# A change to a kernel

A Trainium2 kernel in raw Bass. Each change is traced through the code before it is run; then its result is given, and at the end why.

## The inputs

From the reference program:

~~~python
D_MODEL = 1024
BATCH = 1
SEQ = 2048
DEPTH = 2
DEC_BATCH = 8
DEC_SEQ = 1
PAST_LEN = 512
PAGE_SIZE = 128
N_A = DEPTH // 2
N_B = DEPTH - N_A
H_A = 4
DK_A = D_MODEL // 2 // H_A
DV_A = D_MODEL // H_A
DK_TOT = H_A * DK_A
DV_TOT = H_A * DV_A
GATE_RANK = 16
GATE_TAU = 16.0
GLA_CHUNK = 64
GLA_IN = 2 * DK_TOT + 2 * DV_TOT + GATE_RANK
HD_B = 64
H_B = D_MODEL // HD_B
D_B = H_B * HD_B
KV_OUT = 2 * D_B + H_B
Q_BLOCK = 128
EPS = 1e-6
kernel_name = "yoco_gla_fox_decoder_step"
_drawn_inputs = setup_inputs
def setup_inputs(seed: int = 0) -> dict:
    key = jax.random.key(seed)
    ks = jax.random.split(key, 32)
    f32 = jnp.float32
    n_pages = PAST_LEN // PAGE_SIZE
    used = DEC_BATCH * n_pages
    n_pool = used + (used + 3) // 4
    nrm = lambda k, shape, s: jax.random.normal(k, shape, f32) * s
    page_table = jax.random.permutation(ks[0], n_pool)[:used].reshape(DEC_BATCH, n_pages).astype(jnp.int32)
    return {
        "x_prompt": nrm(ks[1], (BATCH, SEQ, D_MODEL), 1.0),
        "x_sample": nrm(ks[2], (DEC_BATCH, DEC_SEQ, D_MODEL), 1.0),
        "c_prompt": nrm(ks[3], (BATCH, D_MODEL), 1.0),
        "c_sample": nrm(ks[4], (DEC_BATCH, D_MODEL), 1.0),
        "state_gla": nrm(ks[5], (N_A, DEC_BATCH, H_A, DK_A, DV_A), 1.0),
        "cache_k": nrm(ks[6], (n_pool, PAGE_SIZE, H_B, HD_B), 1.0),
        "cache_v": nrm(ks[7], (n_pool, PAGE_SIZE, H_B, HD_B), 1.0),
        "cache_logf": jax.nn.log_sigmoid(3.5 + nrm(ks[8], (n_pool, PAGE_SIZE, H_B), 1.5)),
        "page_table": page_table,
        "ada_w": nrm(ks[9], (DEPTH, D_MODEL, 3 * D_MODEL), 0.5 * D_MODEL ** -0.5),
        "ada_b": nrm(ks[10], (DEPTH, 3 * D_MODEL), 0.02),
        "gla_w_in": nrm(ks[11], (N_A, D_MODEL, GLA_IN), D_MODEL ** -0.5),
        "gla_w_g2": nrm(ks[12], (N_A, GATE_RANK, DK_TOT), GATE_RANK ** -0.5),
        "gla_b_g": nrm(ks[13], (N_A, DK_TOT), 0.1),
        "gla_onorm": 1.0 + nrm(ks[14], (N_A, DV_A), 0.02),
        "gla_w_out": nrm(ks[15], (N_A, DV_TOT, D_MODEL), DV_TOT ** -0.5),
        "kv_ada_w": nrm(ks[16], (D_MODEL, 2 * D_MODEL), 0.5 * D_MODEL ** -0.5),
        "kv_ada_b": nrm(ks[17], (2 * D_MODEL,), 0.02),
        "w_kv": nrm(ks[18], (D_MODEL, KV_OUT), D_MODEL ** -0.5),
        "b_f": jax.random.uniform(ks[19], (H_B,), f32, 1.0, 6.0),
        "k_norm": 1.0 + nrm(ks[20], (HD_B,), 0.02),
        "fox_w_in": nrm(ks[21], (N_B, D_MODEL, 2 * D_B), D_MODEL ** -0.5),
        "q_norm": 1.0 + nrm(ks[22], (N_B, HD_B), 0.02),
        "fox_w_out": nrm(ks[23], (N_B, D_B, D_MODEL), D_B ** -0.5),
    }
def setup_inputs(seed=0):
    import zlib
    import numpy as np
    out = dict(_drawn_inputs(seed))
    spreads = {}
    factors = {'cache_logf': 3.871, 'gla_onorm': 8.0, 'k_norm': 2.93, 'q_norm': 8.0}
    for name, (base, spread) in spreads.items():
        noise = np.random.default_rng([zlib.crc32(name.encode()), seed]).standard_normal(out[name].shape)
        drawn = base * np.exp(spread * noise) if base else spread * noise
        out[name] = __import__('jax').numpy.asarray(drawn.astype(out[name].dtype))
    for name, factor in factors.items():
        out[name] = (out[name] * factor).astype(out[name].dtype)
    return out
~~~

## The kernel

This version passes the check below. Parts that the changes do not touch are left out, as marked.

~~~python
from contextlib import ExitStack
import concourse.bass as bass
from concourse import mybir
P = 128
NB = 512
F32 = mybir.dt.float32
F32R = mybir.dt.float32r
BF16 = mybir.dt.bfloat16
I32 = mybir.dt.int32
ALU = mybir.AluOpType
ACT = mybir.ActivationFunctionType
AX = mybir.AxisListType
ds = bass.ds
# ... lines 14 to 22 left out
    g.ident = g.keep("ident", [P, P], F32)
    g.ident16 = g.keep("ident16", [P, P], BF16)
    g.eps = g.keep("eps", [P, 1], F32)
    g.one = g.keep("one", [P, 1], F32)
# ... lines 27 to 45 left out
def modulation_phase(nc, g):
    D, K, NC = g.D, g.K, g.NS + 1
# ... lines 48 to 55 left out
    with ExitStack() as st:
        sb = lambda n, s, d=F32: st.enter_context(nc.sbuf_tensor(n, s, d))
# ... lines 58 to 75 left out
        with nc.Block() as block:
            @block.sync
            def _(sp):
# ... lines 79 to 88 left out
                at = 0
# ... lines 90 to 207 left out
def projection_phase(nc, g, name, x_rows, x_sample, shift_block, scale_block, plan, loads=(), gate=None):
    D, K, T, NT, NS, NC = g.D, g.K, g.T, g.NT, g.NS, g.NS + 1
    HD = g.HD
    UB = NT + 1
    ROUNDS = NT // LINES
    NG = T // NB
# ... lines 214 to 220 left out
    with ExitStack() as st:
        sb = lambda n, s, d=F32: st.enter_context(nc.sbuf_tensor(f"{name}_{n}", s, d))
        sem = lambda n: g.sem(f"{name}_{n}")
# ... lines 224 to 357 left out
        with nc.Block() as block:
# ... lines 359 to 678 left out
            def _(pool):
# ... lines 680 to 695 left out
                pool.tensor_tensor(hs_lo[:, :, 0:NS], f_tile[0][:, 0:K * NS].rearrange("p (k c) -> p k c", c=NS),
                                   hs_hi[:, :, 0:NS].bitcast(F32), ALU.subtract).then_inc(lo_done, 1)
# ... lines 698 to 714 left out
def split_output_weight(act, dve, w_raw, w_hi, w_lo, w_loaded, hi_done, ready, K, row_scale=None, scaled=None):
# ... lines 716 to 722 left out
    if dve is not None:
        if row_scale is not None:
            dve.wait_ge(w_loaded, 16)
            for k in range(K):
                dve.tensor_scalar(w_raw[:, k, :], w_raw[:, k, :], row_scale[k], None, ALU.mult).then_inc(scaled, 1)
# ... lines 728 to 731 left out
def gla_phase(nc, g):
    D, K, NT, NS, HA, DV = g.D, g.K, g.NT, g.NS, g.HA, g.DV
    Q4, HALF = P // 4, P // 2
    NC = NS + 1
    with ExitStack() as st:
        sb = lambda n, s, d=F32: st.enter_context(nc.sbuf_tensor(f"gl_{n}", s, d))
        sem = lambda n: g.sem(f"gl_{n}")
# ... lines 739 to 752 left out
        S = sb("S", [P, HA, DV])
# ... lines 754 to 789 left out
        with nc.Block() as block:
            @block.sync
            def _(sp):
# ... lines 793 to 799 left out
                def load_sg(c):
                    sp.dma_start(sg[:, :], g.sg_gla[ds(c * P, P), :]).then_inc(sg_loaded, 16)
                def load_v(c):
                    sp.dma_start(v[:, :], g.v_gla[ds(c * P, P), :]).then_inc(v_loaded, 16)
                def store_x1(c):
                    sp.dma_start(g.x1[ds(c * P, P), :], y[:, :]).then_inc(x1_stored, 16)
                def step(c, first, last):
# ... lines 807 to 815 left out
                    sp.dma_start(x[:, :], g.i.x_prompt[0, ds(c * P, P), :]).then_inc(x_loaded, 16)
# ... lines 817 to 824 left out
                sp.dma_start(gate[:, :], g.mods[0:1, G0:G0 + D].broadcast_to([P, D])).then_inc(gate_loaded, 16)
# ... lines 826 to 833 left out
                def load_s(s):
# ... lines 835 to 838 left out
                    sp.dma_start(v_all[u], g.v_gla_s[s:s + 1, :].broadcast_to([P, HA * DV])).then_inc(v_all_loaded[u], 16)
# ... lines 840 to 853 left out
            def _(pe):
                def attend(c):
                    pe.wait_ge(att_in_ready, c + 1)
                    for hh in range(HA):
                        a = ps_att[:, hh * P:(hh + 1) * P]
                        pe.matmul(a, k_far[:, hh, :], q_far[:, hh, :], start=True, stop=False, skip_group_check=True)
                        for i in range(2):
                            lo = slice(2 * i * Q4, (2 * i + 1) * Q4)
                            hi = slice((2 * i + 1) * Q4, (2 * i + 2) * Q4)
# ... lines 863 to 933 left out
            def _(act):
# ... lines 935 to 952 left out
                def norm_scale(c, rows=P):
# ... lines 954 to 958 left out
                    act.activation(ln_ms[0:rows, :], stats[0:rows, :], ACT.Ln, scale=1.0 / DV,
                                   bias=g.eps[0:rows, :]).then_inc(stat_chain, 1)
# ... lines 961 to 987 left out
            def _(dve):
# ... lines 989 to 1015 left out
                def mask(c):
                    dve.wait_ge(att_full, c + 1)
                    dve.tensor_tensor(att[:, :, :], ps_att[:, :].rearrange("p (h c) -> p h c", c=P),
                                      g.keep_le[:, :].unsqueeze(1).broadcast_to([P, HA, P]), ALU.mult).then_inc(att_ready, 1)
# ... lines 1020 to 1033 left out
                def low(c):
                    for a in range(2):
                        dve.wait_ge(oT_hi_done, 2 * c + a + 1)
                        dve.tensor_tensor(oT_lo[:, 4 * a:4 * a + 4, :], ps_oT[a], oT_hi[:, 4 * a:4 * a + 4, :].bitcast(F32),
                                          ALU.subtract).then_inc(oT_lo_done, 1)
                def finish(c, x_tile, gate_tile, y_tile, rows=P):
# ... lines 1040 to 1046 left out
                    dve.tensor_tensor(y_tile[0:rows, :], y_tile[0:rows, :], x_tile[0:rows, :], ALU.add).then_inc(y_done, 1)
# ... lines 1048 to 1080 left out
                for s in range(NS):
# ... lines 1082 to 1087 left out
                    for hh in range(HA):
                        cols, at = slice(hh * DV, (hh + 1) * DV), hh * NS + s
# ... lines 1090 to 1092 left out
                    for hh in range(HA):
                        cols, at = slice(hh * DV, (hh + 1) * DV), hh * NS + s
# ... lines 1095 to 1100 left out
                dve.tensor_tensor(oT_lo[:, :, 0:NS], g.bank[4][:, 0:K * NS].rearrange("p (k c) -> p k c", c=NS),
                                  oT_hi[:, :, 0:NS].bitcast(F32), ALU.subtract).then_inc(oT_lo_done, 2)
# ... lines 1103 to 1115 left out
def fox_projections(nc, g):
    with ExitStack() as st:
# ... lines 1118 to 1121 left out
        projection_phase(nc, g, "fox", g.x1, g.x1_s, g.mod_fox, g.mod_fox + g.K, plan,
                         [(norm, g.i.q_norm[0:1, :].broadcast_to([P, g.HD]))])
def attention_phase(nc, g):
    T, NT, HD, HB, NG = g.T, g.NT, g.HD, g.HB, g.T // NB
    R = NB // P
    exp_units = [(G, i) for G in range(NG) for i in range(R * G + R)]
    UN = len(exp_units)
    units_to = lambda G: R * (G + 1) * (G + 2) // 2
    PAIRS = HB // 2
    PG = g.PAGES
# ... lines 1132 to 1140 stand in the diff
                  21: (NEXT, "turn", 2, 0), 23: (NEXT, "m_row", 0, 0), 25: (NEXT, "turn", 2, 1),
                  26: (OWN, "sum", 2, 0), 28: (OWN, "spread", 2, 0), 30: (NEXT, "m_row", 1, 0),
                  32: (NEXT, "turn", 3, 0), 35: (NEXT, "turn", 3, 1), UN: (NEXT, "m_row", 2, 0)}
    def slots_with(*whose):
        slots, n_turn = [[] for _ in range(UN + 1)], 0
        for e, (who, (kind, a, b)) in max_slots:
            if who in whose:
                slots[e].append((who, kind, a, b, e + AHEAD - (UN if who == NEXT else 0)))
                if e + 1 == len(max_slots) or (a, b) in ((R * G + R - 1, G) for G in range(NG)):
# ... lines 1150 to 1156 left out
    for f in [("turn", 0, 0), ("turn", 0, 1), ("turn", 1, 0)] + ahead[0:2] + [("turn", 1, 1)] + ahead[2:4] + \
            [("m_max", 0, 0), ("turn", 2, 0)] + ahead[4:6] + [("m_row", 0, 0)] + ahead[6:8] + [("turn", 2, 1)] + ahead[8:12] + \
            [("m_max", 1, 0), ("turn", 3, 0)] + ahead[12:15] + [("m_row", 1, 0)] + ahead[15:18] + [("turn", 3, 1)] + \
            ahead[18:24] + [("m_max", 2, 0), ("m_row", 2, 0)]:
        first_slots.append((OWN,) + f + ((n_max if f[0] == "max" else FIRST),))
        n_max += f[0] == "max"
        FIRST += f[0] in ("turn", "m_row")
    start_slots, AT_START = slots_with(OWN, NEXT)
    mid_slots, EACH = slots_with(LAST, OWN, NEXT)
    end_slots, _ = slots_with(LAST, OWN)
# ... lines 1167 to 1172 stand in the diff
        sem = lambda n: g.sem(f"at_{n}")
        rows = [sb(f"{n}_rows", [P, NT, P]) for n in "qk"]
# ... lines 1175 to 1181 stand in the diff
        p_sum = [sb(f"p_sum{s}", [P, 2, NB]) for s in range(2)]
# ... lines 1183 to 1189 stand in the diff
        table = sb("table", [1, g.NS * PG], I32)
        half = [slice(0, HD), slice(HD, P)]
        lf, F, in_tile = v[0][0:HB, :, :], v[1][0:HB, :, :], hi[1][1][0:HB, :].bitcast(F32).rearrange("p (t c) -> p t c", c=P)
        f_parts = hi[0][1][0:HB, :], lo[0][1][0:HB, :]
        totals, tile_ones = sb("totals", [HB, NT]), sb("tile_ones", [HB, NT])
        logf_turned, logf_kept, sums_made, sums_stored = sem("logf_turned"), sem("logf_kept"), sem("sums_made"), sem("sums_stored")
        sum_masks = sem("sum_masks")
# ... lines 1197 to 1202 stand in the diff
        st_full, p_ready, p_used, p_added = sem("st_full"), sem("p_ready"), sem("p_used"), sem("p_added")
        o_copied, spread_ready = sem("o_copied"), sem("spread_ready")
        o_stored = [sem(f"o_stored{s}") for s in range(2)]
        table_loaded, lf_loaded = sem("table_loaded"), sem("lf_loaded")
# ... lines 1207 to 1210 left out
        pair_of = lambda b: bank(b, 2).rearrange("p (a c) -> p a c", a=2)
        bank_st, bank_max, bank_o, bank_turn = (0, 2), 4, bank(6), bank(7)
# ... lines 1213 to 1238 left out
            with eng.Fori(0, PAIRS // 2 - 1) as j:
                step(j, 1)
                step(j + 1, 0)
            step(PAIRS // 2 - 1, 1)
# ... lines 1243 to 1251 stand in the diff
        with nc.Block() as block:
            @block.sync
            def _(sp):
                def load_rows(j, u):
                    for tile, src in zip(rows, (g.q_fox, g.k_rows)):
                        sp.dma_start(tile[:, :, :], src.rearrange("(t p) n -> p t n", p=P)[:, :, ds((2 * j + u) * P, P)])\
                            .then_inc(rows_loaded, 16)
                def load_v(j, u):
                    sp.dma_start(v[u][:, :, :], g.v_rows.rearrange("(t p) n -> p t n", p=P)
                                 [:, :, ds((2 * j + u) * P, P)]).then_inc(v_loaded[u], 16)
                def load_f(j, u):
# ... lines 1263 to 1268 stand in the diff
                def filler(j, u, base, kind, G, b, n):
                    if kind != "m_row":
                        return
                    sp.wait_ge(turn_used, base + n + 1 + 1)
                    for a in range(2):
                        for row, src in ((0, m_hi), (1, m_lo)):
                            at = a * HD + row
                            sp.dma_start(more[0][u][at:at + 1, G * NB:(G + 1) * NB].bitcast(F32)
                                         .rearrange("a (r c) -> a r c", c=P), src[a * R:(a + 1) * R, :].bitcast(F32))\
# ... lines 1278 to 1284 stand in the diff
                    sp.dma_start(g.lf_pages[:, w, ds((2 * j + u) * HB, HB)],
                                 g.i.cache_logf[ds(number, 1)].rearrange("a s h -> (a s) h")).then_inc(lf_loaded, 16)
                    sp.wait_ge(page_done, PG * (2 * j + u) + w + 1)
                    sp.dma_start(page[w % 2][:, :], g.i.cache_k[ds(number, 1)].rearrange("a s h d -> (a s) (h d)"))\
                        .then_inc(page_loaded[w % 2], 16)
                def step(j, u):
                    is_more = not is_last(j, u)
                    if is_more:
                        nxt = following(j, u)
                        sp.wait_ge(turn_full, before(j, u))
                        load_rows(*nxt)
                        sp.wait_ge(max_full, UN * (2 * j + u) + AHEAD + 1)
                        if is_first(j, u):
                            sp.wait_ge(cleared, len(clears))
                        load_f(*nxt)
                        load_v(*nxt)
# ... lines 1301 to 1306 stand in the diff
                            elif kind != "sum":
                                filler(*whose(who, j, u), before(j, u), kind, a, b, n)
                        if e in (page_at[1], page_at[3]):
                            load_page(j, u, 2 + (e == page_at[3]))
                        if is_more and e in (page_at[5], page_at[7]):
                            load_page(*nxt, (e == page_at[7]) * 1)
                sp.dma_start(table[:, :], g.i.page_table.rearrange("(a b) n -> a (b n)", a=1)).then_inc(table_loaded, 16)
                load_rows(0, 0)
                load_q_sample(0, 0)
                sp.wait_ge(sums_made, 5)
                load_v(0, 0)
# ... lines 1318 to 1324 stand in the diff
                    filler(0, 0, 0, kind, a, b, n)
                sp.wait_ge(table_loaded, 16)
                load_page(0, 0, 0)
                load_page(0, 0, 1)
                run_steps(sp, step)
                for who, kind, a, b, n in tail_slots:
                    if kind == "spread":
                        store_o(PAIRS // 2 - 1, 1, AFTER, a, n)
                sp.wait_ge(lf_loaded, 16 * g.NS * PG)
                for s in range(2):
                    sp.wait_ge(o_stored[s], 16 * (PAIRS * NG // 2 + 1))
            @block.tensor
            def _(pe):
# ... lines 1338 to 1341 left out
                def two_heads(bank_at, cols, left, right, l_cols, r_cols, first, last):
                    for a in range(2):
                        mm = pe.matmul(bank(bank_at + a)[:, cols], left[half[a], l_cols], right[half[a], r_cols],
                                       start=first, stop=last, skip_group_check=True)
                    return mm
                def turn(j, u, base, a, b, n, at=bank_turn, spare=0):
                    if (a, b) == (0, 0):
                        pe.wait_ge(rows_loaded, 32 * (2 * j + u) + 32)
                    pe.wait_ge(turn_used, base + n + 1 - spare)
                    for r in range(R):
                        mm = pe.transpose(at[:, r * P:(r + 1) * P], rows[b][:, R * a + r, :], g.ident[:, :])
# ... lines 1353 to 1368 stand in the diff
                    pe.matmul(at[0:2 * R, 0:P], m[:, :], g.ident[:, :], start=True, stop=True).then_inc(turn_full, 1)
                def sums(j, u, base, G, n):
                    pe.wait_ge(p_added, UN * (2 * j + u) + units_to(G) + PT)
                    pe.wait_ge(turn_used, base + n + 1)
                    for r in range(R):
                        for a in range(2):
                            mm = pe.matmul(bank_turn[:, 2 * r + a:2 * r + a + 1], p_sum[G % 2][:, a, r * P:(r + 1) * P], ones[:, :],
                                           start=True, stop=True)
                    mm.then_inc(turn_full, 1)
# ... lines 1378 to 1388 stand in the diff
                def logits(j, u, e):
                    G, i = exp_units[e]
                    skip = max(0, i - R * G) * P
                    keys, queries, cols = slice(i * P, (i + 1) * P), slice(G * NB + skip, (G + 1) * NB), slice(skip, NB)
                    b = bank_st[e % 2]
                    two_heads(b, cols, hi[1][u], hi[0][u], keys, queries, i < R * G, False)
                    two_heads(b, cols, hi[1][u], lo[0][u], keys, queries, False, False)
                    two_heads(b, cols, lo[1][u], hi[0][u], keys, queries, False, False)
                    two_heads(b, cols, more[1][u], more[0][u], keys, queries, False, True).then_inc(st_full, 1)
                def weigh_v(j, u, e):
# ... lines 1399 to 1404 left out
                    pe.wait_ge(p_ready, UN * h + e + 1 + 2)
# ... lines 1406 to 1419 left out
                def unit(j, u, e):
# ... lines 1421 to 1427 left out
                    for at, t, c, n in maxes:
                        if c == t // R:
                            max_wait(*at, t, c, n)
# ... lines 1431 to 1433 left out
                    for at, t, c, n in maxes:
                        if c != t // R:
                            max_wait(*at, t, c, n)
# ... lines 1437 to 1462 left out
                pe.wait_ge(max_done, AHEAD + 1)
                pe.wait_ge(turn_used, FIRST + 1)
# ... lines 1465 to 1468 left out
            def _(act):
                def filler(j, u, base, kind, a, b, n, at=bank_turn):
# ... lines 1471 to 1473 left out
                    act.activation(hi[b][u][:, a * NB:(a + 1) * NB], at, ACT.Copy).then_inc(turn_hi, 1)
                def exponential(j, u, e):
# ... lines 1476 to 1478 left out
                    act.wait_ge(st_full, UN * h + e + 1)
                    act.wait_ge(p_used, UN * h + e + 1)
                    act.wait_ge(p_added, UN * h + e + 1)
                    act.activation(p_tile[e % PT][:, :, skip:NB], pair_of(bank_st[e % 2])[:, :, skip:NB], ACT.Exp)\
                       .then_inc(p_ready, 1)
                def copy_o(j, u, G):
                    h = 2 * j + u
                    act.wait_ge(p_used, UN * h + units_to(G) + PT)
                    if G >= 2 or not is_first(j, u):
                        act.wait_ge(turn_used, use_done("spread", j, u, G - 2) + 1)
                    act.activation(o_raw[G % 2][:, :], bank_o, ACT.Copy).then_inc(o_copied, 1)
                def step(j, u):
                    for e in range(UN + 1):
                        if e < UN:
                            exponential(j, u, e)
                        for who, kind, a, b, n in slots_of(j, u)[e]:
                            filler(*whose(who, j, u), before(j, u), kind, a, b, n)
                        for G in range(NG):
                            if units_to(G) == e:
# ... lines 1498 to 1504 stand in the diff
            @block.vector
            def _(dve):
                def filler(j, u, base, kind, a, b, n, at=lambda n: bank_max, turn_at=lambda n: bank_turn):
                    h = 2 * j + u
                    if kind == "turn":
                        dve.wait_ge(turn_hi, 2 * NG * h + 2 * a + b + 1)
                        cols = slice(a * NB, (a + 1) * NB)
                        dve.tensor_tensor(lo[b][u][:, cols], turn_at(n), hi[b][u][:, cols].bitcast(F32), ALU.subtract)\
                           .then_inc(turn_used, 1)
                    if kind == "max":
                        t, c = a, b
                        w = min(NB, (t + 1) * P - c * NB)
# ... lines 1517 to 1524 stand in the diff
                        dve.tensor_reduce(m[:, :].rearrange("p (a r) -> p a r", a=2), chunk_max[:, :, :, 0:G + 1], AX.X, ALU.max)\
                           .then_inc(m_ready, 1)
                    if kind == "m_row":
# ... lines 1528 to 1531 left out
                        dve.tensor_scalar(m_hi[:, :], src, -1.0, None, ALU.mult).then_inc(m_chain, 1)
                        dve.wait_ge(m_chain, NG * h + G + 1)
                        dve.scalar_tensor_tensor(m_lo[:, :], src, -1.0, m_hi[:, :].bitcast(F32), ALU.mult, ALU.subtract)\
                           .then_inc(turn_used, 1)
                def score_page(j, u, n):
# ... lines 1537 to 1539 left out
                    if n % 2 == 0:
                        dve.wait_ge(page_loaded[w % 2], 32 * h + 16 * (w // 2) + 16)
                        dve.tensor_tensor(page[w % 2][:, :], page[w % 2][:, :], q_sample[u][:, :], ALU.mult).then_inc(page_prod, 1)
                    else:
                        dve.wait_ge(page_prod, PG * h + w + 1)
                        dve.tensor_reduce(g.scores[:, w, ds(h * HB, HB)], page[w % 2][:, :].rearrange("p (h d) -> p h d", d=HD),
                                          AX.X, ALU.add).then_inc(page_done, 1)
                def invert(j, u, base, G, n):
                    h, s = 2 * j + u, G % 2
# ... lines 1549 to 1562 stand in the diff
                    elif kind == "spread":
                        finish(j, u, base, a, n)
                    else:
                        filler(j, u, base, kind, a, b, n)
                def step(j, u):
                    for e in range(UN + 1):
# ... lines 1569 to 1572 left out
                def forget_sums():
# ... lines 1574 to 1580 left out
                    dve.tensor_tensor_scan(flat(F), flat(in_tile), flat(lf), 0.0, ALU.mult, ALU.add).then_inc(sums_made, 1)
# ... lines 1582 to 1585 left out
                    dve.tensor_tensor(F[:, 1:, :], F[:, 1:, :], totals[:, 0:NT - 1].unsqueeze(2).broadcast_to([HB, NT - 1, P]),
                                      ALU.add).then_inc(sums_made, 1)
                    dve.wait_ge(sums_made, 3)
                    dve.tensor_scalar(f_parts[0], flat(F), -1.0, None, ALU.mult).then_inc(sums_made, 1)
# ... lines 1590 to 1592 left out
                dve.sem_inc(turn_used, 1)
                dve.sem_inc(max_done, 1)
# ... lines 1595 to 1597 left out
                for s in range(2):
                    dve.sem_inc(o_stored[s], 16)
# ... lines 1600 to 1606 left out
            def _(pool):
# ... lines 1608 to 1615 left out
                def add(j, u, e):
# ... lines 1617 to 1623 left out
                    pool.wait_ge(p_ready, UN * h + e + 1 + 2)
                    if i == 0:
                        pool.tensor_tensor(p_sum[s][:, :, :], p_tile[e % PT][:, :, :],
                                           zero[:, :].unsqueeze(2).broadcast_to([P, 2, NB]), ALU.add).then_inc(p_added, 1)
                    elif i == 1 and G:
                        pool.tensor_tensor(p_sum[s][:, :, :], p_tile[(e - 1) % PT][:, :, :], p_tile[e % PT][:, :, :],
                                           ALU.add).then_inc(p_added, 2)
                    else:
                        pool.wait_ge(p_added, UN * h + e + PT)
                        pool.tensor_tensor(p_sum[s][:, :, skip:NB], p_sum[s][:, :, skip:NB], p_tile[e % PT][:, :, skip:NB],
                                           ALU.add).then_inc(p_added, 1)
# ... lines 1635 to 1638 left out
                pool.wait_ge(cleared, len(clears))
                run_steps(pool, step)
def sample_attention(nc, g):
    NS, HB, HD, D, PG = g.NS, g.HB, g.HD, g.D, g.PAGES
    S = PG * P
    STRIP = P // PG
    AHEAD = 5
    with ExitStack() as st:
        sb = lambda n, s, d=F32: st.enter_context(nc.sbuf_tensor(f"sa_{n}", s, d))
        sem = lambda n: g.sem(f"sa_{n}")
# ... lines 1649 to 1653 left out
        F, totals = sb("F", [P, PG, P]), sb("totals", [P, PG])
        in_page, ones = sb("in_page", [P, PG, P]), sb("ones", [P, PG])
# ... lines 1656 to 1662 left out
        v_loaded = [[sem(f"v_loaded{a}_{half}") for half in range(2)] for a in range(AHEAD)]
# ... lines 1664 to 1670 left out
        def load_pages(eng, b, half):
            if b >= AHEAD:
                eng.wait_ge(v_used, b - AHEAD + 1)
            for s in range(half * PG // 2, (half + 1) * PG // 2):
                number = eng.value_load(table[0:1, PG * b + s:PG * b + s + 1], min_val=0, max_val=g.POOL - 1)
                eng.dma_start(v_page[b % AHEAD][s][:, :], g.i.cache_v[ds(number, 1)].rearrange("a s h d -> (a s) (h d)"))\
                   .then_inc(v_loaded[b % AHEAD][half], 16)
        with nc.Block() as block:
# ... lines 1679 to 1697 left out
            def _(pool):
                pool.memset(in_page[:, :, :], 1.0).then_inc(masks, 1)
                pool.memset(ones[:, :], 1.0).then_inc(masks, 1)
# ... lines 1701 to 1711 left out
                for s in range(PG):
                    pool.wait_ge(pads, 3 + NS + s)
                    pool.affine_select(out=own_head[:, :].rearrange("p (h d) -> p h d", d=HD),
                                       in_=own_head[:, :].rearrange("p (h d) -> p h d", d=HD),
                                       compare_op=ALU.not_equal, fill=1.0, base=-STRIP * s,
                                       pattern=[[-1, HB], [0, HD]], channel_multiplier=1).then_inc(pads, 1)
# ... lines 1718 to 1720 left out
            def _(pe):
# ... lines 1722 to 1730 left out
                def weigh(b):
                    for half in range(2):
                        pe.wait_ge(v_loaded[b % AHEAD][half], 16 * PG // 2 * (b // AHEAD + 1))
# ... lines 1734 to 1757 left out
            def _(dve):
# ... lines 1759 to 1762 left out
                dve.tensor_tensor(q_row[:, :], q_row[:, :], k_row[:, :], ALU.mult).then_inc(chain, 1)
                dve.wait_ge(chain, 1)
                dve.tensor_reduce(logit[:, S:S + 1], q_row[:, :], AX.X, ALU.add).then_inc(chain, 1)
                dve.wait_ge(chain, 2)
                flat = lambda a: a[:, :, :].rearrange("p n c -> p (n c)")
                dve.tensor_tensor_scan(flat(F), flat(in_page), g.bank[0][:, 0:S], 0.0, ALU.mult, ALU.add).then_inc(chain, 1)
                dve.wait_ge(chain, 3)
                dve.tensor_tensor_scan(totals[:, :], ones[:, :], F[:, :, P - 1], 0.0, ALU.mult, ALU.add).then_inc(chain, 1)
                dve.wait_ge(chain, 4)
                dve.tensor_tensor(pages(logit), g.bank[1][:, 0:S].rearrange("p (n c) -> p n c", c=P), F[:, :, :],
                                  ALU.subtract).then_inc(chain, 1)
                dve.wait_ge(chain, 5)
                dve.tensor_tensor(pages(logit)[:, 1:, :], pages(logit)[:, 1:, :],
                                  totals[:, 0:PG - 1].unsqueeze(2).broadcast_to([P, PG - 1, P]), ALU.subtract).then_inc(chain, 1)
                dve.wait_ge(chain, 6)
                dve.tensor_tensor(lf_row[:, :], lf_row[:, :], totals[:, PG - 1:PG], ALU.add).then_inc(chain, 1)
                dve.wait_ge(chain, 7)
                dve.tensor_tensor(logit[:, S:S + 1], logit[:, S:S + 1], lf_row[:, :], ALU.subtract).then_inc(chain, 1)
                dve.wait_ge(chain, 8)
                dve.tensor_reduce(m[:, :], logit[:, :], AX.X, ALU.max).then_inc(chain, 1)
                dve.wait_ge(chain, 9)
                dve.tensor_scalar(logit[:, :], logit[:, :], m[:, :], None, ALU.subtract).then_inc(chain, 1)
# ... lines 1785 to 1788 left out
                dve.tensor_scalar(logit[:, :], logit[:, :], share[:, :], None, ALU.mult).then_inc(chain, 1)
# ... lines 1790 to 1795 left out
                dve.tensor_tensor(heads(v_new[:, :]), heads(v_new[:, :]),
                                  p_new[:, :].unsqueeze(2).broadcast_to([NS, HB, HD]), ALU.mult).then_inc(o_chain, 1)
# ... lines 1798 to 1807 left out
                for a in range(2):
                    cols = slice(a * NB, (a + 1) * NB)
                    dve.tensor_tensor(o[:, cols], v_new[:, cols], ps_o[a][0:NS, :], ALU.add).then_inc(o_chain, 1)
def output_phase(nc, g):
    D, K, NT, NS = g.D, g.K, g.NT, g.NS
    NG, R, UNITS = g.T // NB, NB // P, NT + 1
# ... lines 1814 to 1816 left out
    with ExitStack() as st:
        sb = lambda n, s, d=F32: st.enter_context(nc.sbuf_tensor(f"out_{n}", s, d))
        sem = lambda n: g.sem(f"out_{n}")
# ... lines 1820 to 1839 left out
        with nc.Block() as block:
            @block.sync
            def _(sp):
# ... lines 1843 to 1870 left out
                sp.dma_start(gate[:, :], g.mods[0:1, G0:G0 + D].broadcast_to([P, D])).then_inc(gates_loaded, 16)
# ... lines 1872 to 1933 left out
            def _(dve):
                def gate_o(n):
                    if n == SAMPLE:
                        dve.wait_ge(s_turned, 1)
                        dve.tensor_tensor(og_s[:, :], g.bank[0][:, 0:K * NS], sg_sT[:, :], ALU.mult).then_inc(og_ready, 1)
                    else:
                        u, cols = tile_cols(n)
                        dve.wait_ge(o_loaded[u], 32 * (tile_of(n) // R // 2) + 32)
                        dve.tensor_tensor(oT[u][:, :, cols], oT[u][:, :, cols], sgT[u][:, :, cols], ALU.mult).then_inc(og_ready, 1)
                def low(n):
# ... lines 1944 to 1946 left out
                    if n == SAMPLE:
                        dve.tensor_tensor(og_lo[n % 2][:, 0:K * NS], og_s[:, :], og_hi[n % 2][:, 0:K * NS].bitcast(F32),
                                          ALU.subtract).then_inc(lo_done, 1)
# ... lines 1950 to 1954 left out
                def finish(n):
# ... lines 1956 to 1966 left out
                    dve.tensor_tensor(y[u][0:rows, :], y[u][0:rows, :], x[u][0:rows, :], ALU.add).then_inc(y_done, 1)
                for k in range(K):
                    dve.wait_ge(w_hi_done, k + 1)
                    dve.tensor_tensor(w_lo[:, k, :], w_raw[:, k, :], w_hi[:, k, :].bitcast(F32), ALU.subtract).then_inc(w_ready, 1)
# ... lines 1971 to 1981 left out
def build(nc, inp, out):
    with ExitStack() as ctx:
# ... lines 1984 to 1987 left out
        def sem(name):
            sems.append(nc.alloc_semaphore(name))
            return sems[-1]
        g.sem = sem
# ... lines 1992 to 1998 left out
        g.T, g.D = inp.x_prompt.shape[1:]
# ... lines 2000 to 2002 left out
        g.POOL, g.PAGE, g.HB, g.HD = inp.cache_k.shape
# ... lines 2004 to 2007 left out
        T, D, NS, K = g.T, g.D, g.NS, g.K
        dram = lambda n, s: nc.dram_tensor(n, s, F32, kind="Internal").ap()
# ... lines 2010 to 2014 left out
        g.logf_all = g.keep("logf_all", [P, g.NT * g.HB], F32)
        g.logf_s = g.keep("logf_s", [NS, g.HB], F32)
        QK = g.HA * g.DK
        g.qT, g.kT, g.bT = dram("qT", (QK, T)), dram("kT", (QK, T)), dram("bT", (QK, T))
        g.v_gla, g.sg_gla = dram("v_gla", (T, g.HA * g.DV)), dram("sg_gla", (T, g.HA * g.DV))
        c = g.HA * NS
        g.qT_s, g.kT_s, g.aT_s = dram("qT_s", (P, c)), dram("kT_s", (P, c)), dram("aT_s", (P, c))
# ... lines 2022 to 2028 stand in the diff
        run(make_constants)
        run(modulation_phase)
        run(gla_projections)
        run(gla_phase)
# ... lines 2033 to 2040 left out
def kernel(x_prompt, x_sample, c_prompt, c_sample, state_gla, cache_k, cache_v, cache_logf, page_table, ada_w,
# ... lines 2042 to 2048 left out
    def load(name, a):
        arrays[f"in_{name}"] = a = np.ascontiguousarray(a)
        return nc.dram_tensor(f"in_{name}", a.shape, mybir.dt.from_np(a.dtype), kind="ExternalInput").ap()
    def store(name, shape):
        shapes[name] = shape
        return nc.dram_tensor(f"out_{name}", shape, F32, kind="ExternalOutput").ap()
# ... lines 2055 to 2095 left out
~~~

## The check

Each version is built for the chip and then run in the instruction-level simulator with its race detector on. The run must end, and the outputs must be finite and agree with the reference within bounds. A version can fail by a data race, a semaphore race, a deadlock, NaN or inf, wrong values, a read of memory that it has not written, or a refusal by the build. The simulator fills memory that was never written with NaN and refuses most reads of bytes that still belong to an earlier tile. The race detector takes semaphore waits and drains, with what follows from them, as order. Queue order serves between TensorE's matmuls and transposes, except in the row-tile case below; on another engine it does not order a compute instruction's write after an earlier compute instruction's read, whatever the distance. It also counts as data races, when nothing orders them, two engines on one PSUM bank and 32-partition quadrant, reads included; two matmuls from different row tiles of one tiling mode into one bank and quadrant; and two Pool instructions in which different Q7 cores both read or both write the same 16 partitions, the cores being counted from each operand's start partition. A wait on an engine's compute instruction covers its earlier compute instructions. Most reads of SBUF or PSUM bytes last written under another tensor's name are refused, padding included.

## Change 1, to the kernel above

~~~diff
--- before.py
+++ after.py
@@ -1132,9 +1132,10 @@
     assert PG == 4 and PAIRS == g.NS and PAIRS % 2 == 0
     OWN, NEXT, LAST = 0, 1, 2
     maxima_of = lambda G: [("max", t, c) for t in range(R * G, R * G + R) for c in range(G + 1)]
+    last_maxima = [("max", t, c) for c in range(NG) for t in range(T // P - R, T // P)]
     ahead = [f for G in range(NG - 1) for f in maxima_of(G)]
     AHEAD = len(ahead)
-    max_slots = list(enumerate([(OWN, f) for f in maxima_of(NG - 1)] + [(NEXT, f) for f in ahead]))
+    max_slots = list(enumerate([(OWN, f) for f in last_maxima] + [(NEXT, f) for f in ahead]))
     turn_slots = {2: (LAST, "sum", 3, 0), 4: (LAST, "spread", 3, 0), 6: (OWN, "sum", 0, 0), 8: (OWN, "spread", 0, 0),
                   9: (NEXT, "turn", 0, 0), 11: (NEXT, "turn", 0, 1), 13: (NEXT, "turn", 1, 0), 14: (OWN, "sum", 1, 0),
                   16: (OWN, "spread", 1, 0), 17: (OWN, "m_row", 3, 0), 18: (NEXT, "turn", 1, 1),
@@ -1167,6 +1168,7 @@
     tail_slots = [(LAST,) + f[1:4] + (n,) for n, f in enumerate(f for f in turn_slots.values() if f[0] == LAST)]
     AT_END = sum(f[1] in ("sum", "spread", "m_row") for slot in end_slots for f in slot)
     page_at = (1, 5, 10, 15, 20, 27, 33, 38)
+    f_slots = (R, 2 * R, 3 * R, 4 * R)
     PT = 5
     with ExitStack() as st:
         sb = lambda n, s, d=F32: st.enter_context(nc.sbuf_tensor(f"at_{n}", s, d))
@@ -1175,7 +1177,8 @@
         hi = [[sb(f"{n}T_hi{u}", [P, T], F32R) for u in range(2)] for n in "qk"]
         lo = [[sb(f"{n}T_lo{u}", [P, T], F32R) for u in range(2)] for n in "qk"]
         more = [[sb(f"{n}_more{u}", [P, T], F32R) for u in range(2)] for n in "qk"]
-        pick_f = sb("pick_f", [P, P], F32R)
+        f_wide = sb("f_wide", [P, 2, T])
+        max_zero = sb("max_zero", [P, 1])
         ones, zero = sb("ones", [P, 1]), sb("zero", [P, 1])
         v = [sb(f"v{u}", [P, NT, P]) for u in range(2)]
         p_tile = [sb(f"p{s}", [P, 2, NB]) for s in range(PT)]
@@ -1183,7 +1186,8 @@
         chunk_max = sb("chunk_max", [P, 2, R, NG])
         m = sb("m", [P, 2 * R])
         m_hi, m_lo = sb("m_hi", [2 * R, P], F32R), sb("m_lo", [2 * R, P], F32R)
-        o_raw, spread, o = ([sb(f"{n}{s}", [P, NB]) for s in range(2)] for n in ("o_raw", "spread", "o"))
+        o_raw = [sb(f"o_raw{s}", [P, NB]) for s in range(2)]
+        spread, o = sb("spread", [P, NB]), sb("o", [P, NB])
         share = [sb(f"share{s}", [P, 2 * R]) for s in range(2)]
         q_sample = [sb(f"q_sample{u}", [P, g.D]) for u in range(2)]
         page = [sb(f"page{w}", [P, g.D]) for w in range(2)]
@@ -1197,6 +1201,8 @@
         cleared = sem("cleared")
         rows_loaded, f_loaded = sem("rows_loaded"), sem("f_loaded")
         v_loaded = [sem(f"v_loaded{u}") for u in range(2)]
+        f_wide_loaded = [sem(f"f_wide_loaded{c}") for c in range(NG)]
+        max_chain = sem("max_chain")
         turn_full, turn_hi, turn_used = sem("turn_full"), sem("turn_hi"), sem("turn_used")
         max_full, max_done, m_ready, m_chain = sem("max_full"), sem("max_done"), sem("m_ready"), sem("m_chain")
         m_stored = sem("m_stored")
@@ -1243,9 +1249,7 @@
         def more_clears(u):
             return [(more[b][u][:, :].bitcast(F32), 0.0) for b in range(2)] + \
                    [(more[b][u][rows_, :].bitcast(F32), 1.0) for b in range(2) for rows_ in (slice(0, 4), slice(HD, HD + 4))]
-        clears = [(ones[:, :], 1.0), (zero[:, :], 0.0), (pick_f[:, :].bitcast(F32), 0.0)]
-        clears += [(pick_f[at:at + 4, :].bitcast(F32), 1.0) for at in (0, HD)]
-        clears += [(pick_f[at:at + 2, :].bitcast(F32), 0.0) for at in (0, HD)]
+        clears = [(ones[:, :], 1.0), (zero[:, :], 0.0)]
         clears += more_clears(0)
         CLEARED = len(clears)
         clears += more_clears(1)
@@ -1263,6 +1267,10 @@
                     for a in range(2):
                         sp.dma_start(more[1][u][a * HD + 2:a * HD + 4, :].bitcast(F32),
                                      g.f_both[ds(4 * (2 * j + u) + 2 * a, 2), :]).then_inc(f_loaded, 16)
+                def load_f_wide(j, u, c):
+                    sp.dma_start(f_wide[:, :, c * NB:(c + 1) * NB],
+                                 g.F[ds(2 * (2 * j + u), 2), c * NB:(c + 1) * NB].rearrange("(o a) t -> o a t", o=1)
+                                 .broadcast_to([P, 2, NB])).then_inc(f_wide_loaded[c], 16)
                 def load_q_sample(j, u):
                     sp.dma_start(q_sample[u][:, :], g.q_fox_s[ds(2 * j + u, 1), :].broadcast_to([P, g.D]))\
                         .then_inc(q_sample_loaded[u], 16)
@@ -1278,7 +1286,7 @@
                                 .then_inc(m_stored, 16)
                 def store_o(j, u, base, G, n):
                     sp.wait_ge(turn_used, base + n + 1 + 1)
-                    sp.dma_start(g.o_foxT[ds((2 * j + u) * P, P), G * NB:(G + 1) * NB], o[G % 2][:, :])\
+                    sp.dma_start(g.o_foxT[ds((2 * j + u) * P, P), G * NB:(G + 1) * NB], o[:, :])\
                       .then_inc(o_stored[G % 2], 16)
                 def load_page(j, u, w):
                     number = sp.value_load(table[0:1, ds(PG * (2 * j + u) + w, 1)], min_val=0, max_val=g.POOL - 1)
@@ -1301,6 +1309,9 @@
                         sp.wait_ge(page_done, PG * (2 * j + u) + 2)
                         load_q_sample(*nxt)
                     for e in range(UN + 1):
+                        if is_more and e in f_slots:
+                            sp.wait_ge(max_done, UN * (2 * j + u) + AHEAD + R * f_slots.index(e) + R + 1)
+                            load_f_wide(*nxt, f_slots.index(e))
                         for who, kind, a, b, n in slots_of(j, u)[e]:
                             if kind == "spread":
                                 store_o(*whose(who, j, u), before(j, u), a, n)
@@ -1318,7 +1329,10 @@
                 both = g.f_both.rearrange("(h a) t -> h a t", a=2)
                 for a, part in enumerate(f_parts):
                     sp.dma_start(both[:, a, :], part.bitcast(F32)).then_inc(sums_stored, 16)
-                sp.wait_ge(sums_stored, 32)
+                sp.dma_start(g.F, F.rearrange("p t c -> p (t c)")).then_inc(sums_stored, 16)
+                sp.wait_ge(sums_stored, 48)
+                for c in range(NG):
+                    load_f_wide(0, 0, c)
                 sp.wait_ge(cleared, CLEARED)
                 load_f(0, 0)
                 for who, kind, a, b, n in first_slots:
@@ -1353,16 +1367,14 @@
                     mm.then_inc(turn_full, 1)
                 def max_wait(j, u, t, c, n, spare=0):
                     h = 2 * j + u
-                    if (t, c) == (0, 0):
-                        pe.wait_ge(f_loaded, 32 * h + 32)
                     if t % R == 0 and c == 0:
                         pe.wait_ge(turn_hi, 2 * NG * h + 2 * (t // R) + 2)
                     pe.wait_ge(max_done, UN * h + n + 1 - spare)
                 def maxima(j, u, t, c, at=bank_max):
                     w = min(NB, (t + 1) * P - c * NB)
                     keys, diagonal = slice(c * NB, c * NB + w), c == t // R
-                    two_heads(at, slice(0, w), hi[0][u], hi[1][u], slice(t * P, (t + 1) * P), keys, not diagonal, False)
-                    two_heads(at, slice(0, w), pick_f, more[1][u], slice(0, P), keys, False, True).then_inc(max_full, 1)
+                    two_heads(at, slice(0, w), hi[0][u], hi[1][u], slice(t * P, (t + 1) * P), keys, not diagonal, True)\
+                        .then_inc(max_full, 1)
                 def m_row(j, u, base, G, n, at=bank_turn, spare=0):
                     pe.wait_ge(m_ready, NG * (2 * j + u) + G + 1 + 1)
                     pe.wait_ge(turn_used, base + n + 1 - spare)
@@ -1378,11 +1390,13 @@
                 def spread_out(j, u, base, G, n):
                     pe.wait_ge(spread_ready, NG * (2 * j + u) + G + 1)
                     for r in range(R):
-                        mm = pe.transpose(bank_turn[:, r * P:(r + 1) * P], spread[G % 2][:, r * P:(r + 1) * P], g.ident[:, :])
+                        mm = pe.transpose(bank_turn[:, r * P:(r + 1) * P], spread[:, r * P:(r + 1) * P], g.ident[:, :])
                     mm.then_inc(turn_full, 1)
                 def logits_wait(j, u, e):
                     h = 2 * j + u
                     G, i = exp_units[e]
+                    if e == 0:
+                        pe.wait_ge(f_loaded, 32 * h + 32)
                     if i == 0:
                         pe.wait_ge(m_stored, 64 * (NG * h + G) + 64 + 64)
                     pe.wait_ge(p_ready, UN * h + e + 1)
@@ -1498,7 +1512,7 @@
                                 copy_o(j, u, G)
                 act.sem_inc(p_ready, 2)
                 act.sem_inc(o_copied, 1)
-                act.wait_ge(sums_stored, 32)
+                act.wait_ge(sums_stored, 48)
                 for who, kind, a, b, n in first_slots:
                     filler(0, 0, 0, kind, a, b, n, first_turn(n))
                 run_steps(act, step)
@@ -1517,8 +1531,12 @@
                         if t % R == 0 and c == 0:
                             dve.wait_ge(m_ready, NG * h + t // R + 1)
                         dve.wait_ge(max_full, UN * h + n + 1)
-                        dve.tensor_reduce(chunk_max[:, :, t % R, c], pair_of(at(n))[:, :, 0:w], AX.X, ALU.max)\
-                           .then_inc(max_done, 1)
+                        dve.wait_ge(f_wide_loaded[c], 16 * h + 16)
+                        dve.tensor_copy(max_zero[:, :], g.eps[:, :])
+                        for a in range(2):
+                            op = dve.tensor_tensor_reduce(pair_of(at(n))[:, a, 0:w], pair_of(at(n))[:, a, 0:w], f_wide[:, a, c * NB:c * NB + w],
+                                                          1.0, -3.0e38, ALU.add, ALU.max, chunk_max[:, a, t % R, c:c + 1])
+                        op.then_inc(max_done, 1)
                     if kind == "m_max":
                         G = a
                         dve.wait_ge(max_done, UN * h + units_to(G) + 1)
@@ -1549,14 +1567,14 @@
                     dve.wait_ge(turn_full, base + n + 1)
                     dve.reciprocal(share[s][:, :], bank_turn[:, 0:2 * R]).then_inc(turn_used, 1)
                     dve.wait_ge(turn_used, base + n + 1 + 1)
-                    dve.tensor_copy(spread[s][:, :].rearrange("p (r d) -> p r d", d=HD),
+                    dve.tensor_copy(spread[:, :].rearrange("p (r d) -> p r d", d=HD),
                                     share[s][:, :].unsqueeze(2).broadcast_to([P, 2 * R, HD])).then_inc(spread_ready, 1)
                 def finish(j, u, base, G, n):
                     h, s = 2 * j + u, G % 2
                     dve.wait_ge(turn_full, base + n + 1)
                     dve.wait_ge(o_copied, NG * h + G + 1 + 1)
-                    dve.wait_ge(o_stored[s], 16 * (NG // 2 * h + G // 2) + 16)
-                    dve.tensor_tensor(o[s][:, :], o_raw[s][:, :], bank_turn, ALU.mult).then_inc(turn_used, 1)
+                    dve.wait_ge(o_stored[1 - s], 16 * (NG // 2 * h + (G + 1) // 2) + 16)
+                    dve.tensor_tensor(o[:, :], o_raw[s][:, :], bank_turn, ALU.mult).then_inc(turn_used, 1)
                 def turn_op(j, u, base, kind, a, b, n):
                     if kind == "sum":
                         invert(j, u, base, a, n)
@@ -2022,7 +2040,7 @@
         g.v_gla_s, g.sg_gla_s = dram("v_gla_s", (NS, g.HA * g.DV)), dram("sg_gla_s", (NS, g.HA * g.DV))
         g.x1, g.x1_s = dram("x1", (T, D)), dram("x1_s", (NS, D))
         g.q_fox, g.sg_foxT, g.o_foxT = dram("q_fox", (T, D)), dram("sg_foxT", (D, T)), dram("o_foxT", (D, T))
-        g.f_both = dram("f_both", (2 * g.HB, T))
+        g.f_both, g.F = dram("f_both", (2 * g.HB, T)), dram("F", (g.HB, T))
         g.k_rows, g.v_rows = (a[0].rearrange("t h d -> t (h d)") for a in (out.k_prompt, out.v_prompt))
         g.o_fox_s = dram("o_fox_s", (NS, D))
         g.q_fox_s, g.sg_fox_sT = dram("q_fox_s", (NS, D)), dram("sg_fox_sT", (P, K * NS))
~~~

### Trace

1. The hunks in order.
- Slots: `last_maxima` runs c outer, t inner for the last query group. `f_slots = (R, 2 * R, 3 * R, 4 * R)` = (4, 8, 12, 16).
- Tiles: `pick_f` goes. `f_wide` [P, 2, T] and `max_zero` [P, 1] come. `spread` and `o` shrink from two tiles to one.
- Semaphores: `f_wide_loaded[c]` for four c, and `max_chain`, which no printed line uses.
- `clears` loses the `pick_f` entries.
- SP: `load_f_wide`, a third store `g.F <- F`, `sums_stored` 48, refills in `step`.
- PE: the `f_loaded` wait moves to `logits_wait`; `maxima` loses its `pick_f` product.
- ACT waits 48. DVE replaces `tensor_reduce` by a copy and two `tensor_tensor_reduce`. `invert` and `finish` use single tiles.
- DRAM: `g.F` (HB, T).

2. Constants: T=2048, NB=512, so NG=4, R=4, UN=4+8+12+16=40, AHEAD=4+8+12=24. `last_maxima` has 4·4=16 entries, the same set as `maxima_of(3)`, so UN holds. Its first entry is (12, 0), so the `t % R == 0 and c == 0` waits on `turn_hi` and `m_ready` still come before the group's other maxima.

3. Is `f_wide[c]` refilled before its last reader ends? At e=4 of head h, SP waits `max_done >= 40h+24+0+4+1`. One unit is the initial `dve.sem_inc(max_done, 1)`; 24 are the ahead maxima, 4 the slots 0 to 3, exactly the c=0 ones. At e=16 the wait is 40h+24+12+4+1, covering c=3. The final `op` carries the increment, and a wait on it covers the a=0 instruction. The next head's reader waits `f_wide_loaded[c] >= 16(h+1)+16`; the initial fill gave 16, and each refill adds 16. The counts close. Each c has its own semaphore, and the next fill is issued only after a reader waited for the previous, so increments of two fills cannot mix.

4. Can those waits form a cycle? The ahead maximum with c=0 at slot 16 of h needs the refill issued at e=4, which needs slots 0 to 3 only. The one with c=2 needs the refill of e=12. Own c=3 maxima at slots 12 to 15 need the refill of the preceding head's e=16. Every dependency points to an earlier slot; at the last head `is_more` stops refills.

5. Is F intact when stored? `F` is `v[1][0:HB]`. SP waits `sums_made` 5 before the stores, then `sums_stored` 48 before going on. The load into `v[1]` is in `step(0, 0)`, later on SP. ACT's turns wait 48 too, so the third DMA is covered. `load_f_wide(0, 0, c)` reads `g.F` after the 48, so DRAM is written before its first read.

6. Single `spread`: could `invert` for G=1 overwrite what PE reads for G=0? `invert` waits `turn_full >= base + n + 1` for its own sums, which PE issues after the G=0 `spread_out` transposes; a wait on a PE instruction covers earlier ones. Closed.

7. Single `o`: `finish` must wait for the previous store. G=0 waits `o_stored[1] >= 32h+16`: initial 16 plus two odd stores per earlier head. G=1 waits `o_stored[0] >= 16(2h+1)+16`, G=2 `o_stored[1] >= 16(2h+1)+16`, G=3 `o_stored[0] >= 16(2h+2)+16`. Each names precisely the preceding store.

8. Moved `f_loaded`: `maxima` no longer reads `more`, and the first reader is the last product in `logits`. `logits_wait` at e=0 waits 32h+32, two loads of 16 per head. SP waits `cleared` before `load_f`, so the ones rows are ordered as well.

9. New DVE operands: in0 and out are the same fp32 PSUM half, in1 is `f_wide` in SBUF. One PSUM tensor input and a 4-byte PSUM write agree with the Trainium skill's PSUM page. `chunk_max[:, a, t % R, c:c + 1]` is [P, 1]. PE reuses the bank only after `max_done`.

10. `max_zero` is written by every maximum and never read. In steady state DVE's `max_full` wait follows PE's `max_done` wait for the preceding maximum, ordering the two writes. In the opening slots `spare` may loosen that; those calls are left out. The check names only write-after-read as unserved by queue order, so this stays a small risk.

11. Space: f_wide adds 16384 B; `pick_f` (512) and two 2048 B tiles leave. The main tiles printed sum to about 196 KiB of 208 KiB; the rest is left out, so no total can be formed.

12. Does the new maximum compute the old quantity? Old: `pick_f` had ones in rows at+2 and at+3, picking `more[1]` rows 2:4. Those rows come from `f_both`, whose first part is `tensor_scalar(f_parts[0], flat(F), -1.0, None, ALU.mult)`. The maximum was therefore over q·k − F. New: `sp.dma_start(g.F, F...)` stores F itself, and the reduce uses `ALU.add`, giving q·k + F.

13. Could F have been negated before the store? `sums_made` counts scan, totals, add (3), `f_parts[0]` (4), leaving one increment, for the low part stored beside it. The printed lines never negate F in place. Could the logits have changed sign too? `logits` still multiplies `more[1]` by `more[0]`, whose rows 2:4 are ones against −F, and whose rows 0, 1 are −m. The exponent is q·k − F − m with m = max(q·k + F).

14. A wrong m cancels in softmax unless the exponent leaves fp32 range. F is a running sum of log forget gates, so it falls from near 0. With `b_f` uniform in 1 to 6, a head with b near 2 loses roughly 0.2 per token, some −350 over 2048 tokens. For a late query, recent keys have −F near +350, whereas m is led by early keys with F near 0. Both maxima hold similar q·k terms, so the exponent reaches hundreds, past fp32's 88. Only an F under about 90 in all 16 heads would escape, and the spread of `b_f` makes that very unlikely. Were F of the other sign, every exponent would underflow, the sum would be 0 and its reciprocal inf.

15. `ACT.Exp` then writes inf into `p_tile`; `p_sum` becomes inf, its reciprocal 0, and the product with `o_raw` NaN. Synchronisation counts close, with only the `max_zero` doubt and unseen space against them. The sign error holds on every schedule. The forecast is inf or NaN in the prompt's attention.

Verdict before the run: it produces NaN or inf (chance of passing: 4 in 100).

### Result

The version failed with a data race.

~~~text
RaceCondition: Single-core race (core 0)
WRITE(at_max_zero) without proper synchronization with prior op WRITE(at_max_zero) which is DVE instruction #1771, but this WRITE is only synchronized with DVE instructions through #1768.
Prior Instruction I-17215 : DVE TensorCopy wait:S[at_f_wide_loaded0]>=16 out=[dt.float32@at_max_zero_set:[[1, 128], [1, 1]]] in=[dt.float32@eps_set:[[1, 128], [1, 1]]] 
Current Instruction I-17220 : DVE TensorCopy wait:S[at_f_wide_loaded0]>=16 out=[dt.float32@at_max_zero_set:[[1, 128], [1, 1]]] in=[dt.float32@eps_set:[[1, 128], [1, 1]]] 
~~~

## Trying a fix

The message named the race: DVE #1771 (I-17215) and I-17220 both write `max_zero`, with DVE ordered only through #1768. Nothing reads the tile, so the copy can go. Steps 12 and 13 found a second fault, `+ F` for `- F`, which needs `ALU.subtract`.

~~~diff
--- before.py
+++ after.py
@@ -1179,5 +1179,4 @@
         more = [[sb(f"{n}_more{u}", [P, T], F32R) for u in range(2)] for n in "qk"]
         f_wide = sb("f_wide", [P, 2, T])
-        max_zero = sb("max_zero", [P, 1])
         ones, zero = sb("ones", [P, 1]), sb("zero", [P, 1])
         v = [sb(f"v{u}", [P, NT, P]) for u in range(2)]
@@ -1533,8 +1532,7 @@
                         dve.wait_ge(max_full, UN * h + n + 1)
                         dve.wait_ge(f_wide_loaded[c], 16 * h + 16)
-                        dve.tensor_copy(max_zero[:, :], g.eps[:, :])
                         for a in range(2):
                             op = dve.tensor_tensor_reduce(pair_of(at(n))[:, a, 0:w], pair_of(at(n))[:, a, 0:w], f_wide[:, a, c * NB:c * NB + w],
-                                                          1.0, -3.0e38, ALU.add, ALU.max, chunk_max[:, a, t % R, c:c + 1])
+                                                          1.0, -3.0e38, ALU.subtract, ALU.max, chunk_max[:, a, t % R, c:c + 1])
                         op.then_inc(max_done, 1)
                     if kind == "m_max":
~~~

With the copy gone, neighbouring maxima write separate `chunk_max` columns and PSUM halves that PE reuses only after `max_done`. Subtracting F restores the maximum of q·k − F, the exponent's own key term, so the exponent stays bounded. No count changes and space falls slightly. The main remaining risk is the moved `f_loaded` wait, whose order against the next `load_f` rests on left-out PE lines, and the operand order of the fused reduction. Chance of passing: 82 in 100.

The patched version passed the check.

Step 10 had pointed at the tile and called it a small risk; the message, not the step, named the race and its two instructions. The patch cures both faults: it drops a write that nothing read and restores −F in the maximum. It adds no wait and gives up no overlap; only the unused scratch tile goes. The run, not made on a chip, clears the moved `f_loaded` wait under this check. The two hunks were not tested apart, so that the sign alone would have failed the run stays unproven. The unused `max_chain` could go too.

## Why change 1 failed

The deciding rule is the checker's: waits and drains make order, and between one engine's compute instructions queue order serves only TensorE's matmuls and transposes, except in the row-tile case. The message applies it to a write after a write.

Before the change a maximum wrote only its own column of `chunk_max`, so no two neighbours shared bytes.

The second rule: the m that is subtracted has to lie near the maximum of what `logits` forms, key bias −F included, or the exponent can leave the fp32 range. It need not be that maximum exactly: `maxima` multiplies only the `hi` parts.

On this pair only the checker objects: nothing reads `max_zero`, both copies write eps, and the Trainium skill's PSUM page calls the VectorE queue strict FIFO.

The trace in hindsight. Step 10 stood at the place and let it go: "The check names only write-after-read as unserved by queue order, so this stays a small risk." That assumed VectorE queue order serves a write after a write. Between one engine's compute instructions the check grants queue order to TensorE's matmuls and transposes alone, so each pair of copies needed a wait or an explicit drain. The step also saw that `spare` may loosen that wait. The printed `- spare` and the per-`n` bank argument `at(n)` suggest that PE runs ahead in the opening, though the call is left out.

Step 15 then ranked badly. The opening maxima run before this phase's first `ACT.Exp`, so a race there is met before the forecast inf could be.

The sign fault of steps 12 to 14 stands on the code: the patched version has `ALU.subtract` and its values agree with the reference. The inf or NaN forecast from `ALU.add` was never reached by a run.

The counts in steps 2, 3 and 7 hold on recounting.

To carry over. When a change makes an engine other than TensorE write one scratch tile in every iteration, find the wait or drain that orders each write after the previous one, the prologue with its spare banks included, even if nothing reads the tile.
